# Column-tiled prep product for the SSM kernel matrix, with a delayed transpose and regrouped prep waits

A Trainium2 kernel in raw Bass, reviewed for correctness before it was run.

## The reference

~~~python
import math
import jax, jax.numpy as jnp
from jax import lax
import numpy as np
D_MODEL = 1024
BATCH = 1
SEQ = 256
DEPTH = 2
D_MIX = D_MODEL
SSM_WIDTH = D_MIX // 2
SSM_CH = 16
SSM_GROUPS = SSM_WIDTH // SSM_CH
SSM_STATE = 64
GM_WIDTH = D_MIX - SSM_WIDTH
GM_HEADS = 4
GM_HEAD_DIM = GM_WIDTH // GM_HEADS
GM_CHUNK = 128
D_FF = ((8 * D_MODEL // 3 + 127) // 128) * 128
IN_COLS = SSM_WIDTH + 2 * GM_WIDTH
EPS = 1e-6
DT_MIN = 1e-3
DT_MAX = 1e-1
kernel_name = "hybrid_s5_gmlp_macaron"
def rmsnorm(x, g):
    xf = x.astype(jnp.float32)
    y = xf * lax.rsqrt(jnp.mean(xf * xf, axis=-1, keepdims=True) + EPS)
    return (y * g.astype(jnp.float32)).astype(x.dtype)
def swiglu(h, w_in, w_out):
    gu = h @ w_in
    g, u = gu[..., :D_FF], gu[..., D_FF:]
    return (jax.nn.silu(g) * u) @ w_out
def s5_group(u, a_re, a_im, log_dt, b_re, b_im, c_re, c_im, d_skip, glu_w, glu_b):
    bsz, seq = u.shape[0], u.shape[1]
    f32 = jnp.float32
    ug = u.reshape(bsz, seq, SSM_GROUPS, SSM_CH).astype(f32)
    lam = lax.complex(a_re.astype(f32), a_im.astype(f32))
    dt = jnp.exp(log_dt.astype(f32))[:, None]
    lam_bar = jnp.exp(lam * dt)
    b_mat = lax.complex(b_re.astype(f32), b_im.astype(f32))
    b_bar = ((lam_bar - 1.0) / lam)[..., None] * b_mat
    bu = jnp.einsum('blgc,gpc->blgp', ug, b_bar)
    a_elems = jnp.broadcast_to(lam_bar, (seq, SSM_GROUPS, SSM_STATE))
    def combine(left, right):
        a_l, b_l = left
        a_r, b_r = right
        return a_r * a_l, a_r * b_l + b_r
    def scan_one(bu_b):
        _, h = lax.associative_scan(combine, (a_elems, bu_b), axis=0)
        return h
    h = jax.vmap(scan_one)(bu)
    c_mat = lax.complex(c_re.astype(f32), c_im.astype(f32))
    y = jnp.einsum('blgp,gcp->blgc', h, c_mat).real + d_skip.astype(f32) * ug
    y = jax.nn.gelu(y)
    z = jnp.einsum('blgc,gce->blge', y, glu_w.astype(f32)) + glu_b.astype(f32)
    out = z[..., :SSM_CH] * jax.nn.sigmoid(z[..., SSM_CH:])
    return out.reshape(bsz, seq, SSM_WIDTH).astype(u.dtype)
def gmlp_group(u, v, v_gain, w_s, b_s):
    bsz, seq = u.shape[0], u.shape[1]
    u = jax.nn.gelu(u)
    v = jax.nn.gelu(v).reshape(bsz, seq // GM_CHUNK, GM_CHUNK, GM_HEADS, GM_HEAD_DIM)
    v = rmsnorm(v, v_gain.reshape(GM_HEADS, GM_HEAD_DIM))
    mask = jnp.tril(jnp.ones((GM_CHUNK, GM_CHUNK), dtype=bool))
    ws = jnp.where(mask[None], w_s, jnp.zeros_like(w_s))
    s = jnp.einsum('hts,bnshd->bnthd', ws, v) + b_s.T[None, None, :, :, None]
    return u * s.reshape(bsz, seq, GM_WIDTH)
def setup_inputs(seed: int = 0) -> dict:
    key = jax.random.key(seed)
    ks = jax.random.split(key, 26)
    f32 = jnp.float32
    nrm = lambda k, shape, scale: scale * jax.random.normal(k, shape, f32)
    gain = lambda k, shape: 1.0 + 0.05 * jax.random.normal(k, shape, f32)
    n_idx = jnp.arange(SSM_STATE, dtype=f32)
    return {
        "x": jax.random.normal(ks[0], (BATCH, SEQ, D_MODEL), f32),
        "norm_ffn1": gain(ks[1], (DEPTH, D_MODEL)),
        "ffn1_w_in": nrm(ks[2], (DEPTH, D_MODEL, 2 * D_FF), D_MODEL ** -0.5),
        "ffn1_w_out": nrm(ks[3], (DEPTH, D_FF, D_MODEL), D_FF ** -0.5),
        "norm_mix": gain(ks[4], (DEPTH, D_MODEL)),
        "mix_w_in": nrm(ks[5], (DEPTH, D_MODEL, IN_COLS), D_MODEL ** -0.5),
        "ssm_a_re": -0.5 + nrm(ks[6], (DEPTH, SSM_GROUPS, SSM_STATE), 0.01),
        "ssm_a_im": math.pi * n_idx + nrm(ks[7], (DEPTH, SSM_GROUPS, SSM_STATE), 0.01),
        "ssm_log_dt": jax.random.uniform(ks[8], (DEPTH, SSM_GROUPS), f32,
                                         math.log(DT_MIN), math.log(DT_MAX)),
        "ssm_b_re": nrm(ks[9], (DEPTH, SSM_GROUPS, SSM_STATE, SSM_CH), (2 * SSM_CH) ** -0.5),
        "ssm_b_im": nrm(ks[10], (DEPTH, SSM_GROUPS, SSM_STATE, SSM_CH), (2 * SSM_CH) ** -0.5),
        "ssm_c_re": nrm(ks[11], (DEPTH, SSM_GROUPS, SSM_CH, SSM_STATE), (2 * SSM_STATE) ** -0.5),
        "ssm_c_im": nrm(ks[12], (DEPTH, SSM_GROUPS, SSM_CH, SSM_STATE), (2 * SSM_STATE) ** -0.5),
        "ssm_d": nrm(ks[13], (DEPTH, SSM_GROUPS, SSM_CH), 1.0),
        "ssm_glu_w": nrm(ks[14], (DEPTH, SSM_GROUPS, SSM_CH, 2 * SSM_CH), SSM_CH ** -0.5),
        "ssm_glu_b": nrm(ks[15], (DEPTH, SSM_GROUPS, 2 * SSM_CH), 0.02),
        "gm_v_gain": gain(ks[16], (DEPTH, GM_WIDTH)),
        "gm_w_s": nrm(ks[17], (DEPTH, GM_HEADS, GM_CHUNK, GM_CHUNK), 0.5 * GM_CHUNK ** -0.5),
        "gm_b_s": 1.0 + nrm(ks[18], (DEPTH, GM_HEADS, GM_CHUNK), 0.1),
        "gain_ssm_out": gain(ks[19], (DEPTH, SSM_WIDTH)),
        "gain_gm_out": gain(ks[20], (DEPTH, GM_WIDTH)),
        "mix_w_out": nrm(ks[21], (DEPTH, D_MIX, D_MODEL), D_MIX ** -0.5),
        "norm_ffn2": gain(ks[22], (DEPTH, D_MODEL)),
        "ffn2_w_in": nrm(ks[23], (DEPTH, D_MODEL, 2 * D_FF), D_MODEL ** -0.5),
        "ffn2_w_out": nrm(ks[24], (DEPTH, D_FF, D_MODEL), D_FF ** -0.5),
        "norm_final": gain(ks[25], (D_MODEL,)),
    }
def reference(x, norm_ffn1, ffn1_w_in, ffn1_w_out, norm_mix, mix_w_in,
              ssm_a_re, ssm_a_im, ssm_log_dt, ssm_b_re, ssm_b_im, ssm_c_re, ssm_c_im,
              ssm_d, ssm_glu_w, ssm_glu_b, gm_v_gain, gm_w_s, gm_b_s,
              gain_ssm_out, gain_gm_out, mix_w_out, norm_ffn2, ffn2_w_in, ffn2_w_out,
              norm_final):
    for l in range(DEPTH):
        x = x + 0.5 * swiglu(rmsnorm(x, norm_ffn1[l]), ffn1_w_in[l], ffn1_w_out[l])
        z = rmsnorm(x, norm_mix[l]) @ mix_w_in[l]
        u_ssm = z[..., :SSM_WIDTH]
        u_gm = z[..., SSM_WIDTH:SSM_WIDTH + GM_WIDTH]
        v_gm = z[..., SSM_WIDTH + GM_WIDTH:]
        y_ssm = s5_group(u_ssm, ssm_a_re[l], ssm_a_im[l], ssm_log_dt[l],
                         ssm_b_re[l], ssm_b_im[l], ssm_c_re[l], ssm_c_im[l],
                         ssm_d[l], ssm_glu_w[l], ssm_glu_b[l])
        y_gm = gmlp_group(u_gm, v_gm, gm_v_gain[l], gm_w_s[l], gm_b_s[l])
        y = jnp.concatenate([rmsnorm(y_ssm, gain_ssm_out[l]),
                             rmsnorm(y_gm, gain_gm_out[l])], axis=-1)
        x = x + y @ mix_w_out[l]
        x = x + 0.5 * swiglu(rmsnorm(x, norm_ffn2[l]), ffn2_w_in[l], ffn2_w_out[l])
    return rmsnorm(x, norm_final)
_drawn_inputs = setup_inputs
def setup_inputs(seed=0):
    import zlib
    import numpy as np
    out = dict(_drawn_inputs(seed))
    spreads = {}
    factors = {'ssm_a_re': 200.0,
     'ssm_glu_b': 2.83,
     'gm_v_gain': 5.142,
     'norm_ffn2': 2.919,
     'ssm_a_im': 26.688,
     'ssm_log_dt': 26.976,
     'ssm_b_re': 35.792,
     'ssm_b_im': 36.144,
     'ssm_c_re': 36.472,
     'ssm_c_im': 36.96}
    for name, (base, spread) in spreads.items():
        noise = np.random.default_rng([zlib.crc32(name.encode()), seed]).standard_normal(out[name].shape)
        drawn = base * np.exp(spread * noise) if base else spread * noise
        out[name] = __import__('jax').numpy.asarray(drawn.astype(out[name].dtype))
    for name, factor in factors.items():
        out[name] = (out[name] * factor).astype(out[name].dtype)
    return out
~~~

## The kernel before

This version passed the check below.

Parts that the change does not touch are left out, as marked.

~~~python
import math
from contextlib import ExitStack
import numpy as np
import concourse.bass as bass
from concourse import mybir
F32 = mybir.dt.float32
F32R = mybir.dt.float32r
I32 = mybir.dt.int32
ALU = mybir.AluOpType
ACT = mybir.ActivationFunctionType
AXX = mybir.AxisListType.X
DEPTH, L, D, P = 2, 256, 1024, 128
FF = 2816
KT = D // P
FT = FF // P
UB = FF // 256
G, CH, ST = 32, 16, 64
NQ = G // 2
T = 4
NC = L // T
HEADS = 4
EPS = 1e-6
RAW, RING = 3, 4
UP1, DN1 = 0, 4 * UB
IN, OUT = DN1 + FT, DN1 + FT + 12
UP2 = OUT + KT
DN2 = UP2 + 4 * UB
HALVES = DN2 + FT
UPS, DNS = (UP1, UP2), (DN1, DN2)
GAIN_OUT = 3 * KT * DEPTH
GAINS = GAIN_OUT + 2 * 4 * DEPTH
PREP = 7
LOADS, LATE = 8, 3
PREP_SMALL = (0, 0)
GROUP_AT = ((9, 14, 16, 18), (11, 14, 16, 18))
SLOT_GM, SLOT_SSM = (4, 5, 6, 7), (0, 1, 4, 5)
ACC_FFN1, ACC_GM, ACC_SSM, ACC_FFN2 = range(4)
def half(l, h):
    return l * HALVES + h
def residuals(l, a):
    return 4 * (4 * l + a)
def sums(l, a):
    return 3 * (4 * l + a)
def norm_no(l, i):
    return 3 * l + i
def banks_of_stages():
    roles, out = (0, 1, 2, 3), {}
    for l in range(DEPTH):
        for stage in ("ffn1", "mix", "ffn2"):
            out[l, stage] = roles
            c0, c1, t0, t1 = roles
            roles = (c1, c0, t0, t1) if stage == "mix" else (t1, c1, c0, t0)
    out[DEPTH, "end"] = roles
    return out
ROLES = banks_of_stages()
def build(nc, a, out):
    stack = ExitStack()
    with stack:
        def sb(name, shape, dt=F32):
            return stack.enter_context(nc.sbuf_tensor(name, shape, dt))
        def sem(name):
            return stack.enter_context(nc.semaphore(name))
        with ExitStack() as first_use:
            h_hi = first_use.enter_context(nc.sbuf_tensor("h_hi", [P, FT, L], F32R))
            h_lo = first_use.enter_context(nc.sbuf_tensor("h_lo", [P, FT, L], F32R))
# ... lines 66 to 73 left out
        with ExitStack() as first_use:
            bp = first_use.enter_context(nc.sbuf_tensor("bp", [P, 4, 2, 4, T, CH], F32))
            b_raw = first_use.enter_context(nc.sbuf_tensor("b_raw", [P, 2, NQ, CH], F32))
# ... lines 77 to 87 left out
        junk = [sil[:, t].rearrange("p h m -> p (h m)") for t in range(2)]
        cw = sb("cw", [P, 2, NQ, T + 1, 2, CH])
        eb = sb("eb", [P, NQ, 2, P])
        gfin = eb[:, 0:4].rearrange("p q r m -> p (q r m)")
        kt_w = sb("kt_w", [P, NQ, T, 32])
        cosn = sb("cosn", [P, NQ, NC])
        sinn = sb("sinn", [P, NQ, NC])
        decay = sb("decay", [P, NQ, NC])
        gw = sb("gw", [P, HEADS, 2, P])
        ws_raw = sb("ws_raw", [P, HEADS, P])
        ws_p = cosn[:].rearrange("p q n -> p (q n)")[:, 0:HEADS * P].rearrange("p (i s) -> p i s", i=HEADS)
        ws_t = ws_raw
        vgain = sb("vgain", [P, 512])
        ident = sb("ident", [P, P])
        neg_half = sb("neg_half", [P, 1])
        neg_one = sb("neg_one", [P, 1])
        gain_rows = ws_p[0:GAINS, 0, :]
        gains = sb("gains", [P, GAINS])
        ssq = sb("ssq", [P, 4])
        ms_c = sb("ms_c", [P, 2])
        rstd_c = sb("rstd_c", [P, 2])
        w1 = sb("w1", [P, 2, 4, T, 2, CH])
        m_sb = sb("m_sb", [P, NQ, 32])
        cd = bp[:, 0:2].rearrange("p a r b s c -> p (a r b s c)").rearrange(
            "p (e r q c) -> p e r q c", e=2, r=2, c=CH)
        pt1 = sb("pt1", [P, NQ * 32])
        pt2 = sb("pt2", [P, NQ * 32])
        spk = decay[0:16].rearrange("p q n -> p (q n)")[:, 0:4 * P].rearrange("p (i m) -> p i m", i=4)
        c_raw = pt1[:].rearrange("p (i q m) -> p i q m", i=2, q=2)
        sraw = sb("sraw", [16, 34])
        gb_raw = sb("gb_raw", [2 * HEADS, P])
        bs_raw = sb("bs_raw", [HEADS, P])
        bs_p = sb("bs_p", [HEADS, P])
        sv = sb("sv", [P, 76])
        sc = sb("sc", [P, 36, NQ])
        ki = sb("ki", [P, 2 * NQ], I32)
        vss = sb("vss", [P, 8])
        vms = sb("vms", [P, 8])
        vrs = sb("vrs", [P, 8])
        oss = sb("oss", [P, 2])
        oms = sb("oms", [P, 4])
        ors = sb("ors", [P, 4])
        bank = [stack.enter_context(nc.psum_tensor(f"bank{i}", [P, 512], F32)) for i in range(8)]
# ... lines 131 to 293 left out
        def _(pe):
# ... lines 295 to 328 left out
            def up_block(l, j, b):
                f = 2 * l + j
                pair = ROLES[l, stage_of(2 * j)][b % 2]
                if b > 1:
                    pe.wait_ge(hid_done, 2 * UB * f + 2 * (b - 2) + 2)
                for hh in range(4):
                    wide_half(l, 2 * j, UPS[j] + 4 * b + hh, hh, b == 0, pair)
# ... lines 336 to 339 left out
            def hidden_turn(l, j, b):
                f = 2 * l + j
                t0 = ROLES[l, stage_of(2 * j)][2]
                pe.wait_ge(hid_done, 2 * UB * f + 2 * b + 2)
                if b > 1:
                    pe.wait_ge(hlo_done, UB * f + b - 1)
                for ft in range(2):
                    for h in range(2):
                        c = ft * L + h * P
                        ins = nc.tensor.transpose(bank[2 * t0 + b % 2][:, c:c + P],
                                                  hid[:, b % 2, h, ft * P:ft * P + P], ident[:, :])
                ins.then_inc(hT_done, 1)
            def rows_part(s, a_hi, a_lo, pairs, first, last, parts):
                for c, h in parts:
                    tok = slice(h * P, h * P + P)
                    w = slice(c * 512, c * 512 + 512)
                    ins = three(bank[2 * pairs[c] + h][:, :], a_hi[:, tok], a_lo[:, tok],
                                w_hi[:, s, w], w_lo[:, s, w], first, last)
                return ins
            def rows_half(s, a_hi, a_lo, pairs, first, last):
                return rows_part(s, a_hi, a_lo, pairs, first, last, ((0, 0), (0, 1), (1, 0), (1, 1)))
            def last_rows(l, h, a_of, pairs, c, t, final):
                tok, w = slice(t * P, t * P + P), slice(c * 512, c * 512 + 512)
                for q in range(2):
                    s = half(l, h + q) % RING
                    a_hi, a_lo = a_of(q)
                    ins = three(bank[2 * pairs[c] + t][:, :], a_hi[:, tok], a_lo[:, tok],
                                w_hi[:, s, w], w_lo[:, s, w], False, q == 1)
                    if c and t:
                        ins.then_inc(half_done, 1)
                    elif q:
                        ins.then_inc(acc_done, 1)
            def stage_end(l, h, a_of, pairs, nxt):
                for q in range(2):
                    pe.wait_ge(lo_done, half(l, h + q) + 1)
                last_rows(l, h, a_of, pairs, 0, 0, nxt is None)
                if nxt is None:
                    last_rows(l, h, a_of, pairs, 1, 0, True)
                    last_rows(l, h, a_of, pairs, 0, 1, True)
                    last_rows(l, h, a_of, pairs, 1, 1, True)
                    return
                last_rows(l, h, a_of, pairs, 0, 1, False)
                x_turn(*nxt, 0, 0)
                last_rows(l, h, a_of, pairs, 1, 0, False)
                x_turn(*nxt, 0, 1)
                last_rows(l, h, a_of, pairs, 1, 1, False)
                x_turn(*nxt, 1, 0)
            def prep_small(p, o):
                pe.wait_ge(small_done, p * 2 + 1)
                for i in range(4):
                    nc.tensor.transpose(o[:, 16 * i:16 * i + 16], spk[:, i, :], ident[0:16, 0:16])
                nc.tensor.transpose(o[:, 64:72], gb_raw[:, :], ident[0:8, 0:8])
                nc.tensor.transpose(o[:, 72:76], bs_p[:, :], ident[0:4, 0:4]).then_inc(prep_mm, 1)
            def prep_c(p, o):
                pe.wait_ge(c_full, p * 128 + 128)
                for i in range(2):
                    for q8 in range(2):
                        ins = nc.tensor.transpose(o[:, (2 * i + q8) * P:(2 * i + q8 + 1) * P],
                                                  c_raw[:, i, q8, :], ident[:, :])
                ins.then_inc(prep_mm, 1)
            def prep_ws(p, o):
                pe.wait_ge(prep_ev, p * PREP + 1)
                pe.wait_ge(small_done, p * 2 + 2)
                for i in range(HEADS):
                    ins = nc.tensor.transpose(o[:, i * P:(i + 1) * P], ws_p[:, i, :], ident[:, :])
                ins.then_inc(prep_mm, 1)
            def prep_group(p, n, o_w, o_m):
                pe.wait_ge(prep_ev, p * PREP + 3 + n)
                pe.wait_ge(w1_done, p * 4 + n + 1)
                for k in range(2):
                    for q in range(4):
                        nc.tensor.transpose(o_w[k][:, q * P:(q + 1) * P],
                                            w1[:, k, q].rearrange("p s g c -> p (s g c)"), ident[:, :])
                for q in range(4):
                    for r in range(2):
                        ins = mm(o_m[:, q * 32:(q + 1) * 32],
                                 w1[:, r, q].rearrange("p s g c -> p (s g c)"),
                                 cw[:, r, n * 4 + q, 0, :, :].rearrange("p g c -> p (g c)"),
                                 start=r == 0, stop=r == 1)
                ins.then_inc(prep_mm, 1)
            def ffn(l, j):
                f = 2 * l + j
                c0, c1, t0, t1_ = ROLES[l, stage_of(2 * j)]
                for b in range(UB):
                    up_block(l, j, b)
                    if f < DEPTH:
                        if f == b == 0:
                            pe.wait_ge(gain_full, 16 * 4)
                            nc.tensor.transpose(bank[2 * t1_ + 1][:, 0:GAINS], gain_rows,
                                                ident[0:GAINS, 0:GAINS]).then_inc(gain_t, 1)
                        if f == 0 and b == 1:
                            pe.wait_ge(gain_done, 2)
                        if b == PREP_SMALL[f] + 1:
                            prep_c(f, bank[2 * t1_ + 1])
                        if b == 8:
                            prep_ws(f, bank[2 * t1_])
                pairs = (t1_, c1)
                if f < DEPTH:
                    pe.wait_ge(prep_ev, f * PREP + 3)
                pe.wait_ge(hid_done, 2 * UB * f + 2 * (UB - 2) + 2)
                for k in range(FT - 2):
                    h = DNS[j] + k
                    pe.wait_ge(hlo_done, UB * f + k // 2 + 1)
                    pe.wait_ge(lo_done, half(l, h) + 1)
                    rows_half(half(l, h) % RING, h_hi[:, k, :], h_lo[:, k, :], pairs, k == 0, False).then_inc(half_done, 1)
                    if k == 1:
                        hidden_turn(l, j, UB - 1)
                    if f < DEPTH and k in GROUP_AT[f]:
                        n = GROUP_AT[f].index(k)
                        if n == 0:
                            pe.wait_ge(hlo_done, UB * f + UB)
                        prep_group(f, n, (bank[2 * c0], bank[2 * c0 + 1]), bank[2 * t0])
                if f < DEPTH:
                    pe.wait_ge(prep_ev, f * PREP + PREP)
                pe.wait_ge(hlo_done, UB * f + UB)
                nxt = (l, 1) if j == 0 else (l + 1, 0) if l + 1 < DEPTH else None
                stage_end(l, DNS[j] + FT - 2, lambda q: (h_hi[:, FT - 2 + q, :], h_lo[:, FT - 2 + q, :]), pairs, nxt)
            def in_block(l, b, part):
                c0, c1, t0, t1_ = ROLES[l, "mix"]
                for hh in part:
                    wide_half(l, 1, IN + 4 * b + hh, hh, b == 0, (c0, c1, c0)[b])
            def mix(l):
                c0, c1, t0, t1_ = ROLES[l, "mix"]
                e = [[bank[2 * t + hf] for hf in range(2)] for t in (t0, t1_)]
                in_block(l, 0, range(4))
                in_block(l, 1, range(1))
                pe.wait_ge(u_done, l * 2 + 2)
                pe.wait_ge(prep_ev, l * PREP + PREP)
                for hf in range(2):
                    for r in range(2):
                        for q8 in range(8):
                            q = 8 * hf + q8
                            ins = mm(e[r][hf][:, q8 * NC:(q8 + 1) * NC], eb[:, q, r, :],
                                     u_blk[:, q].rearrange("p h n -> p (h n)"), start=True, stop=True)
                    ins.then_inc(e_done, 1)
                in_block(l, 1, range(1, 4))
                pe.wait_ge(zs_done, l * 2 + 2)
                in_block(l, 2, range(4))
                y = (bank[2 * t0], bank[2 * t0 + 1])
                def y_sum(hf, weights, rows, first, last):
                    for q8 in range(8):
                        q = 8 * hf + q8
                        ins = mm(y[hf][:, q8 * NC:(q8 + 1) * NC], weights(q), rows(q), start=first and q8 == 0,
                                 stop=last, skip_group_check=True)
                    return ins
                pe.wait_ge(rot_done, l * 8 + 8)
                pe.wait_ge(ktw_done, l * 10 + 10)
# ... lines 487 to 495 left out
                def y_states(hf):
# ... lines 497 to 500 left out
                    y_sum(hf, lambda q: cw[:, 1, q, 1:T + 1].rearrange("p j g c -> p (j g c)"),
                          lambda q: h_im[:, q, 0:NC], False, True).then_inc(y_done, 1)
                def y_turn(src, pair):
                    for i in range(HEADS):
# ... lines 505 to 512 left out
                y_states(1)
                def out_rows(k, tile, n, pairs, first, last):
                    h = OUT + k
                    pe.wait_ge(lo_done, half(l, h) + 1)
# ... lines 517 to 523 left out
                pe.wait_ge(yg_done, l * 2 + 2)
                rows_part(s, x_hi[:, 4, :], x_lo[:, 4, :], (t0, t1_), True, False, ((0, 1),)).then_inc(half_done, 1)
                out_rows(1, 5, 2, (t0, t1_), False, False).then_inc(half_done, 1)
                pe.wait_ge(ug_done, l * 2 + 2)
                pe.wait_ge(yt_done, l * 4 + 4)
                y_turn(ug, c0)
                out_rows(2, 6, 3, (t0, t1_), False, False).then_inc(half_done, 1)
                pe.wait_ge(gw_full, (l + 1) * 16 * 16)
                for i in range(HEADS):
# ... lines 533 to 540 left out
                for c in range(2):
                    for t in range(2):
                        tok, w = slice(t * P, t * P + P), slice(c * 512, c * 512 + 512)
                        ins = three(bank[2 * (t0, t1_)[c] + t][:, :], x_hi[:, 7, tok], x_lo[:, 7, tok],
                                    w_hi[:, s, w], w_lo[:, s, w], False, True)
                        ins.then_inc(half_done if c and t else acc_done, 1)
                pe.wait_ge(ylo_done, l * 8 + 8)
                for k in range(2):
                    out_rows(4 + k, SLOT_SSM[k], 5 + k, (c1, c0), k == 0, False).then_inc(half_done, 1)
                pe.wait_ge(x_done, residuals(l, ACC_GM) + 4)
                pe.wait_ge(oadd_done, l + 1)
# ... lines 552 to 561 left out
            nc.tensor.transpose(bank[0][:, 0:KT * DEPTH], gain_rows[0:KT * DEPTH],
                                ident[0:KT * DEPTH, 0:KT * DEPTH]).then_inc(gain_t, 1)
            x_turn(0, 0, 0, 0)
            x_turn(0, 0, 0, 1)
# ... lines 566 to 572 left out
        def _(act):
            A = nc.scalar.activation
            def split(l, h):
# ... lines 576 to 585 left out
                if n >= RING:
                    act.wait_ge(half_done, n - RING + 1)
                A(w_hi[:, n % RING, :], raw[:, s, (n % 2) * 1024:(n % 2) * 1024 + 1024], ACT.Copy).then_inc(hi_done, 1)
            def x_split(l, i, c):
                pair = ROLES[l, stage_of(i)][2 + c]
                for j in range(4):
                    k = 4 * c + j
                    act.wait_ge(xT_done, 4 * norm_no(l, i) + k // 2 + 1)
                    A(x_hi[:, k, :], turned(pair, j), ACT.Copy, scale=gain_of(l, i, k)).then_inc(xhi_done, 1)
            def squares(l, i, c, t):
                if l + i == 0:
                    act.wait_ge(x_full[c][t], 16 * T)
                else:
                    act.wait_ge(x_done, residuals(*came_from(l, i)) + (2 * t + c if l == DEPTH else 2 * c + t) + 1)
                if c:
                    act.wait_ge(sq_done, 4 * norm_no(l, i) + (2 * t if l == DEPTH else t) + 1)
                A(junk[t], x[:, t, c * 512:c * 512 + 512], ACT.Square, scale=1.0 / math.sqrt(D),
                  accum_out=ssq[:, 2 * c + t:2 * c + t + 1]).then_inc(sq_done, 1)
# ... lines 604 to 614 left out
            def gate(l, j, b):
# ... lines 616 to 620 left out
                if b > 1:
                    act.wait_ge(hid_done, 2 * UB * f + 2 * (b - 2) + 2)
                for t in range(2):
                    A(sil[:, b % 2, t, :], bank[2 * pair + t][:, 0:256], ACT.Silu,
                      scale=rstd_c[:, t:t + 1]).then_inc(sil_done, 1)
            def hidden_hi(l, j, b):
                t0 = ROLES[l, stage_of(2 * j)][2]
                act.wait_ge(hT_done, UB * (2 * l + j) + b + 1)
                A(h_hi[:, 2 * b:2 * b + 2, :].rearrange("p k c -> p (k c)"), bank[2 * t0 + b % 2][:, :],
                  ACT.Copy).then_inc(hhi_done, 1)
            def prep_small(p, o):
                act.wait_ge(prep_mm, p * PREP + 1)
                A(sv[:, :], o[:, 0:76], ACT.Copy).then_inc(prep_ev, 1)
            def prep_c(p, o):
                act.wait_ge(prep_mm, p * PREP + 2)
                A(cd[:, 0, 0].rearrange("p q c -> p (q c)"), o[:, 0:256], ACT.Copy)
                A(cd[:, 0, 1].rearrange("p q c -> p (q c)"), o[:, 256:512], ACT.Copy, scale=-1.0).then_inc(prep_ev, 1)
            def prep_ws(p, o):
                act.wait_ge(prep_mm, p * PREP + 3)
                A(ws_t[:].rearrange("p i (j n) -> p i j n", j=T),
                  o.rearrange("p (i n j) -> p i j n", i=HEADS, j=T), ACT.Copy).then_inc(prep_ev, 1)
            def prep_group(p, n, o_w, o_m):
                q = slice(n * 4, n * 4 + 4)
                act.wait_ge(prep_mm, p * PREP + 4 + n)
                for k in range(2):
                    A(eb[:, q, k, :], o_w[k].rearrange("p (q m) -> p q m", q=4), ACT.Copy)
                A(m_sb[:, q, :], o_m[:, 0:P].rearrange("p (q m) -> p q m", q=4), ACT.Copy).then_inc(prep_ev, 1)
            def ffn(l, j):
                f = 2 * l + j
                c0, c1, t0, t1_ = ROLES[l, stage_of(2 * j)]
                norm_in(l, 2 * j, UPS[j])
                for h in range(4, 4 * UB + FT + 2):
                    if h % 4 == 3 and 7 <= h < 7 + 4 * UB:
                        gate(l, j, (h - 7) // 4)
                    split(l, UPS[j] + h)
                    if h % 4 == 1 and 9 <= h < 9 + 4 * UB:
                        hidden_hi(l, j, (h - 9) // 4)
                    if f < DEPTH:
                        if f == 0 and h == 7:
                            act.wait_ge(gain_t, 2)
                            A(gains[:, KT * DEPTH:GAINS], bank[2 * t1_ + 1][:, KT * DEPTH:GAINS],
                              ACT.Copy).then_inc(gain_done, 1)
                        if h == 4 * PREP_SMALL[f] + 9:
                            prep_small(f, bank[2 * t1_])
                        if h == 4 * PREP_SMALL[f] + 11:
                            prep_c(f, bank[2 * t1_ + 1])
                        if h == 4 * 8 + 7:
                            prep_ws(f, bank[2 * t1_][:, :])
                        if h - 4 * UB - 3 in GROUP_AT[f]:
                            prep_group(f, GROUP_AT[f].index(h - 4 * UB - 3),
                                       (bank[2 * c0][:, :], bank[2 * c0 + 1][:, :]), bank[2 * t0])
            def mix(l):
                c0, c1, t0, t1_ = ROLES[l, "mix"]
                norm_in(l, 1, IN)
                for h in range(4, 7):
                    split(l, IN + h)
                act.wait_ge(rstd_done, norm_no(l, 1) + 1)
                act.wait_ge(half_done, half(l, IN + 3) + 1)
                for t in range(2):
                    A(zs(t), bank[2 * c0 + t][:, :], ACT.Copy, scale=rstd_c[:, t:t + 1]).then_inc(zs_done, 1)
                split(l, IN + 7)
                split(l, IN + 8)
                act.wait_ge(msb_done, l + 1)
                for j in range(T):
                    for s in range(j + 1):
                        r = 32 * (T - 1 - (j - s))
                        A(kt_w[32 * s:32 * s + 32, :, j, :], m_sb[r:r + 32, :, :], ACT.Copy).then_inc(ktw_done, 1)
                split(l, IN + 9)
                split(l, IN + 10)
# ... lines 690 to 707 left out
                for t in range(2):
                    A(ug[:, t, :], bank[2 * c0 + t][:, :], ACT.Gelu_apprx_tanh, scale=rstd_c[:, t:t + 1]).then_inc(ug_done, 1)
                split(l, OUT + 3)
                def y_gelu(hf):
# ... lines 712 to 715 left out
                for i in range(HEADS):
                    act.wait_ge(yT_done, l * 4 + i // 2 + 1)
                    A(x_hi[:, SLOT_GM[i], :], turned(t1_, i), ACT.Copy, scale=gain_out_of(l, 1, i)).then_inc(yhi_done, 1)
                y_gelu(1)
                for t in range(2):
# ... lines 721 to 723 left out
                for i in range(HEADS):
                    act.wait_ge(yT_done, l * 4 + 2 + i // 2 + 1)
                    A(by_channel(t2, i), turned(c0, i), ACT.Copy).then_inc(yc_done, 1)
                split(l, OUT + 6)
                for k in range(2):
                    act.wait_ge(z_done, l * 2 + k + 1)
                    for i in range(2 * k, 2 * k + 2):
                        A(by_channel(t3, i), turned(c0, i), ACT.Sigmoid, bias=sv[:, 68 + i:69 + i]).then_inc(sig_done, 1)
                    for i in range(2 * k, 2 * k + 2):
                        act.wait_ge(o_done, l * 4 + i + 1)
# ... lines 734 to 744 left out
            act.wait_ge(gain_t, 1)
            A(gains[:, 0:KT * DEPTH], bank[0][:, 0:KT * DEPTH], ACT.Copy).then_inc(gain_done, 1)
            act.wait_ge(gain_done, 1)
            split(0, 0)
# ... lines 749 to 760 left out
        def _(dve):
            TT, TS, STT = nc.vector.tensor_tensor, nc.vector.tensor_scalar, nc.vector.scalar_tensor_tensor
# ... lines 763 to 772 left out
            def residual(l, acc, pair, last_half, c, t, scale, final=False):
                if c and t:
                    dve.wait_ge(half_done, half(l, last_half) + 1)
                else:
                    dve.wait_ge(acc_done, sums(l, acc) + (2 * t + c if final else 2 * c + t) + 1)
                xb = x[:, t, c * 512:c * 512 + 512]
                STT(xb, bank[2 * pair + t][:, :], scale, xb, ALU.mult, ALU.add).then_inc(x_done, 1)
            def x_rest(l, i, k):
                pair = ROLES[l, stage_of(i)][2 + k // 4]
                dve.wait_ge(xhi_done, 8 * norm_no(l, i) + k // 2 * 2 + 2)
                STT(x_lo[:, k, :], turned(pair, k % 4), gain_of(l, i, k), x_hi[:, k, :].bitcast(F32),
                    ALU.mult, ALU.subtract).then_inc(xlo_done, 1)
            def mean(n, t0=0, t1=2):
                STT(ms_c[:, t0:t1], ssq[:, t0:t1], EPS, ssq[:, 2 + t0:2 + t1], ALU.add, ALU.add).then_inc(ms_done, 1)
            def norm_in(l, i, h, acc, scales, last_half):
                if l + i:
# ... lines 789 to 808 left out
            def hidden(l, j, b):
# ... lines 810 to 813 left out
                if b > 1:
                    dve.wait_ge(hT_done, UB * f + b - 1)
                for t in range(2):
                    dve.wait_ge(sil_done, 2 * UB * f + 2 * b + t + 1)
                    STT(hid[:, b % 2, t, :], bank[2 * pair + t][:, 256:512], rstd_c[:, t:t + 1], sil[:, b % 2, t, :],
                        ALU.mult, ALU.mult).then_inc(hid_done, 1)
            def hidden_lo(l, j, b):
                t0 = ROLES[l, stage_of(2 * j)][2]
                dve.wait_ge(hhi_done, UB * (2 * l + j) + b + 1)
                TT(h_lo[:, 2 * b:2 * b + 2, :].rearrange("p k c -> p (k c)"), bank[2 * t0 + b % 2][:, :],
                   h_hi[:, 2 * b:2 * b + 2, :].rearrange("p k c -> p (k c)").bitcast(F32),
# ... lines 825 to 836 left out
            def mix(l):
# ... lines 838 to 847 left out
                def turn_in(hf):
# ... lines 849 to 853 left out
                    TT(t2[:, q, :], e_im, cosn[:, q, :], ALU.mult).then_inc(rot_done, 1)
                    TT(h_re[:, q, 1:NC + 1], e_re, sinn[:, q, :], ALU.mult).then_inc(rot_done, 1)
                def scan(hf):
                    q = slice(8 * hf, 8 * hf + 8)
# ... lines 858 to 864 left out
                def turn_out(hf):
                    q = slice(8 * hf, 8 * hf + 8)
                    dve.wait_ge(scan_done, l * 4 + 2 * hf + 2)
                    TT(h_re[:, q, 1:NC + 1], t3[:, q, :], cosn[:, q, :], ALU.mult).then_inc(un_done, 1)
                    TT(t2[:, q, :], t1[:, q, :], sinn[:, q, :], ALU.mult).then_inc(un_done, 1)
                    TT(h_im[:, q, 1:NC + 1], t3[:, q, :], sinn[:, q, :], ALU.mult).then_inc(un_done, 1)
                    dve.wait_ge(un_done, l * 8 + 4 * hf + 3)
                    TT(t3[:, q, :], t1[:, q, :], cosn[:, q, :], ALU.mult).then_inc(un_done, 1)
                dve.wait_ge(u_done, l * 2 + 2)
                dve.wait_ge(tables_done, l + 1)
                dve.wait_ge(ku_done, l + 1)
                turn_in(0)
# ... lines 877 to 960 left out
        def _(pool):
            steps = [0]
            def link(ins):
                steps[0] += 1
                ins.then_inc(pool_chain, 1)
                pool.wait_ge(pool_chain, steps[0])
            def restart():
                steps[0] = 0
# ... lines 969 to 978 left out
            def norm(n):
                pool.wait_ge(ms_done, n + 1)
                inv_sqrt(rstd_c[:, :], ms_c[:, :], rstd_done)
            def cmul(o_re, o_im, a_re, a_im, b_re, b_im, u, v):
# ... lines 983 to 990 left out
            MAGIC = 12582912.0
# ... lines 992 to 1009 left out
            def prep_first(p):
                pool.wait_ge(small_full, p * (LOADS * 16) + LOADS * 16)
                copy(spk[:, 2, :].rearrange("q (g p) -> q g p", g=2), spread(sraw[:, 0:2], ST))
                for j in range(T):
# ... lines 1014 to 1017 left out
                ins.then_inc(small_done, 1)
                pool.wait_ge(gain_t, 2)
                link(nc.gpsimd.affine_select(out=ws_raw[:, :, :], in_=ws_raw[:, :, :],
                                             compare_op=ALU.is_ge, fill=0.0, base=0,
# ... lines 1022 to 1028 left out
            def prep_rest(p):
                pool.wait_ge(prep_ev, p * PREP + 1)
                are, aim = sv[:, 0:16], sv[:, 16:32]
                exp(S(0), sv[:, 32:48])
# ... lines 1033 to 1078 left out
                tt(S(32), S(32), S(33), ALU.mult)
                pool.wait_ge(prep_ev, p * PREP + 2)
                pool.wait_ge(late_full, p * (LATE * 16) + LATE * 16)
                lr, li, nli = spread(S(27), CH), spread(S(28), CH), spread(S(35), CH)
                u, v = (t_[:, 0:256].rearrange("p (q c) -> p q c", c=CH) for t_ in (pt1, pt2))
# ... lines 1084 to 1100 left out
                for s in (2, 1, 0):
                    cmul(bps(0, s), bps(1, s), four(lr), four(li), bps(0, s + 1), bps(1, s + 1), u4, v4)
                def make_tables(n, last):
                    if n == 1:
                        pool.wait_ge(prep_ev, p * PREP + 3)
                        link(nc.gpsimd.memset(cosn[:, :, 0:1], 1.0))
                        link(nc.gpsimd.memset(sinn[:, :, 0:1], 0.0))
                        copy(S(0), S(24))
                        copy(S(1), S(26))
                    while n < last:
# ... lines 1111 to 1113 left out
                        n *= 2
                        if n < NC:
                            cmul(S(2), S(3), S(0), S(1), S(0), S(1), S(5), S(6))
                            copy(S(0), S(2))
                            copy(S(1), S(3))
                    if n == NC:
                        copy(decay[:, :, :], spread(S(29), NC))
                        nc.gpsimd.memset(decay[:, :, 0:1], 0.0).then_inc(tables_done, 1)
                for i in range(4):
                    if i:
                        pool.wait_ge(prep_mm, p * PREP + 3 + i)
                    for g2 in range(2):
                        rows = slice(ST * g2, ST * g2 + ST)
                        dst = w1[rows, :, :, :, g2, :].rearrange("p r q s c -> p (r q s) c")
                        ins = nc.gpsimd.tensor_copy(dst, bp[rows, i].rearrange("p r q s c -> p (r q s) c"))
                        if g2:
                            ins.then_inc(w1_done, 1)
                            pool.wait_ge(w1_done, p * 4 + i + 1)
                        else:
                            link(ins)
                    if i == 0:
                        make_tables(1, 16)
                    elif i == 1:
                        make_tables(16, 32)
                pool.wait_ge(prep_ev, p * PREP + PREP)
                dg = pt1[96:128, :].rearrange("p (q c) -> p q c", c=32)
                tt(dg, ident[96:128, 96:128].unsqueeze(1).broadcast_to([32, NQ, 32]),
                   spread(sv[96:128, 48:64], 32), ALU.mult)
                nc.gpsimd.tensor_tensor(m_sb[96:128, :, :], m_sb[96:128, :, :], dg, ALU.add).then_inc(msb_done, 1)
                pool.wait_ge(msb_done, p + 1)
                make_tables(32, NC)
            def mix(l):
                c = slice(1, NC + 1)
                norm(norm_no(l, 1))
                pool.wait_ge(half_done, half(l, DN1 + FT - 1) + 1)
                link(nc.gpsimd.memset(h_re[:, :, 0:1], 0.0))
                nc.gpsimd.memset(h_im[:, :, 0:1], 0.0).then_inc(ku_done, 1)
                for hf in range(2):
                    q = slice(8 * hf, 8 * hf + 8)
                    pool.wait_ge(rot_done, l * 8 + 4 * hf + 2)
                    nc.gpsimd.tensor_tensor(t1[:, q, :], t1[:, q, :], t3[:, q, :], ALU.add).then_inc(turn_done, 1)
                    pool.wait_ge(rot_done, l * 8 + 4 * hf + 4)
                    nc.gpsimd.tensor_tensor(t2[:, q, :], t2[:, q, :], h_re[:, q, c], ALU.subtract).then_inc(turn_done, 1)
                def state(hf):
                    q = slice(8 * hf, 8 * hf + 8)
                    pool.wait_ge(un_done, l * 8 + 4 * hf + 2)
                    nc.gpsimd.tensor_tensor(h_re[:, q, c], h_re[:, q, c], t2[:, q, :], ALU.subtract).then_inc(re_done, 1)
                    pool.wait_ge(un_done, l * 8 + 4 * hf + 4)
                    nc.gpsimd.tensor_tensor(h_im[:, q, c], h_im[:, q, c], t3[:, q, :], ALU.add).then_inc(im_done, 1)
                state(0)
                pool.wait_ge(vsq_done, l + 1)
                for t in range(2):
                    nc.gpsimd.tensor_tensor(vg[:, t, :], vg[:, t, :], vgain[:, :], ALU.mult).then_inc(vgm_done, 1)
                pool.wait_ge(vms_done, l + 1)
                inv_sqrt(vrs[:, :], vms[:, :], vrs_done)
                state(1)
                pool.wait_ge(oms_done, l * 2 + 1)
                inv_sqrt(ors[:, 0:2], oms[:, 0:2], ors_done)
                pool.wait_ge(osq_done, l + 1)
                tt(vn[:, 0, :], vn[:, 0, :], vn[:, 1, :], ALU.add)
                nc.gpsimd.tensor_tensor(vn[:, 0, 0:L], vn[:, 0, 0:L], vn[:, 0, L:2 * L], ALU.add).then_inc(oadd_done, 1)
                pool.wait_ge(oms_done, l * 2 + 2)
                inv_sqrt(ors[:, 2:4], oms[:, 2:4], ors_done)
                if l + 1 < DEPTH:
# ... lines 1178 to 1199 left out
            mix(1)
            pool.wait_ge(ms_done, 3 * DEPTH + 1)
            inv_sqrt(rstd_c[:, 0:1], ms_c[:, 0:1], rstd_done)
            pool.wait_ge(ms_done, 3 * DEPTH + 2)
            inv_sqrt(rstd_c[:, 1:2], ms_c[:, 1:2], rstd_done)
_INS = ["x", "norm_ffn1", "ffn1_w_in", "ffn1_w_out", "norm_mix", "mix_w_in", "ssm_a_re", "ssm_a_im", "ssm_log_dt",
        "ssm_b_re", "ssm_b_im", "ssm_c_re", "ssm_c_im", "ssm_d", "ssm_glu_w", "ssm_glu_b", "gm_v_gain", "gm_w_s",
        "gm_b_s", "gain_ssm_out", "gain_gm_out", "mix_w_out", "norm_ffn2", "ffn2_w_in", "ffn2_w_out", "norm_final"]
def kernel(**inputs):
# ... lines 1209 to 1212 left out
    aps = {n: nc.dram_tensor(f"in_{n}", arrays[f"in_{n}"].shape, F32, kind="ExternalInput").ap() for n in _INS}
    out = nc.dram_tensor("out", (1, L, D), F32, kind="ExternalOutput").ap()
# ... lines 1215 to 1218 left out
~~~

## The change

The per-group SSM product that fills `m_sb` is turned round: `cw` becomes the 32-column stationary operand and `w1` the 128-column moving one. Four pairs then occupy the four column tiles of the array and write the four quadrants of one PSUM bank. The result goes to a new buffer `m_raw` and is transposed back on the tensor engine one group later, so `m_sb` keeps its layout. An eighth prep step finishes the last group, the wait before the end of the FFN is split and moved next to the turns that reuse the banks, and the last table doubling moves ahead of the wait for `m_sb`.

~~~diff
--- before.py
+++ after.py
@@ -28,9 +28,9 @@
 HALVES = DN2 + FT
 UPS, DNS = (UP1, UP2), (DN1, DN2)
 GAIN_OUT = 3 * KT * DEPTH
 GAINS = GAIN_OUT + 2 * 4 * DEPTH
-PREP = 7
+PREP = 8
 LOADS, LATE = 8, 3
 PREP_SMALL = (0, 0)
 GROUP_AT = ((9, 14, 16, 18), (11, 14, 16, 18))
 SLOT_GM, SLOT_SSM = (4, 5, 6, 7), (0, 1, 4, 5)
@@ -107,8 +107,9 @@
         ms_c = sb("ms_c", [P, 2])
         rstd_c = sb("rstd_c", [P, 2])
         w1 = sb("w1", [P, 2, 4, T, 2, CH])
         m_sb = sb("m_sb", [P, NQ, 32])
+        m_raw = sb("m_raw", [P, P])
         cd = bp[:, 0:2].rearrange("p a r b s c -> p (a r b s c)").rearrange(
             "p (e r q c) -> p e r q c", e=2, r=2, c=CH)
         pt1 = sb("pt1", [P, NQ * 32])
         pt2 = sb("pt2", [P, NQ * 32])
@@ -368,9 +369,9 @@
                     if c and t:
                         ins.then_inc(half_done, 1)
                     elif q:
                         ins.then_inc(acc_done, 1)
-            def stage_end(l, h, a_of, pairs, nxt):
+            def stage_end(l, h, a_of, pairs, nxt, prep=None):
                 for q in range(2):
                     pe.wait_ge(lo_done, half(l, h + q) + 1)
                 last_rows(l, h, a_of, pairs, 0, 0, nxt is None)
                 if nxt is None:
@@ -378,12 +379,16 @@
                     last_rows(l, h, a_of, pairs, 0, 1, True)
                     last_rows(l, h, a_of, pairs, 1, 1, True)
                     return
                 last_rows(l, h, a_of, pairs, 0, 1, False)
+                if prep is not None:
+                    pe.wait_ge(prep_ev, prep * PREP + PREP - 1)
                 x_turn(*nxt, 0, 0)
                 last_rows(l, h, a_of, pairs, 1, 0, False)
                 x_turn(*nxt, 0, 1)
                 last_rows(l, h, a_of, pairs, 1, 1, False)
+                if prep is not None:
+                    pe.wait_ge(prep_ev, prep * PREP + PREP)
                 x_turn(*nxt, 1, 0)
             def prep_small(p, o):
                 pe.wait_ge(small_done, p * 2 + 1)
                 for i in range(4):
@@ -402,21 +407,25 @@
                 pe.wait_ge(small_done, p * 2 + 2)
                 for i in range(HEADS):
                     ins = nc.tensor.transpose(o[:, i * P:(i + 1) * P], ws_p[:, i, :], ident[:, :])
                 ins.then_inc(prep_mm, 1)
-            def prep_group(p, n, o_w, o_m):
+            def m_turn(o_m):
+                return nc.tensor.transpose(o_m[:, 0:P], m_raw[:, :], ident[:, :])
+            def prep_group(p, n, o_w, o_x, o_m):
                 pe.wait_ge(prep_ev, p * PREP + 3 + n)
+                if n:
+                    m_turn(o_m)
                 pe.wait_ge(w1_done, p * 4 + n + 1)
                 for k in range(2):
                     for q in range(4):
                         nc.tensor.transpose(o_w[k][:, q * P:(q + 1) * P],
                                             w1[:, k, q].rearrange("p s g c -> p (s g c)"), ident[:, :])
-                for q in range(4):
-                    for r in range(2):
-                        ins = mm(o_m[:, q * 32:(q + 1) * 32],
+                for r in range(2):
+                    for q in range(4):
+                        ins = mm(o_x[32 * q:32 * q + 32, 0:P],
+                                 cw[:, r, n * 4 + q, 0, :, :].rearrange("p g c -> p (g c)"),
                                  w1[:, r, q].rearrange("p s g c -> p (s g c)"),
-                                 cw[:, r, n * 4 + q, 0, :, :].rearrange("p g c -> p (g c)"),
-                                 start=r == 0, stop=r == 1)
+                                 start=r == 0, stop=r == 1, tile_position=(0, 32 * q))
                 ins.then_inc(prep_mm, 1)
             def ffn(l, j):
                 f = 2 * l + j
                 c0, c1, t0, t1_ = ROLES[l, stage_of(2 * j)]
@@ -447,14 +456,16 @@
                     if f < DEPTH and k in GROUP_AT[f]:
                         n = GROUP_AT[f].index(k)
                         if n == 0:
                             pe.wait_ge(hlo_done, UB * f + UB)
-                        prep_group(f, n, (bank[2 * c0], bank[2 * c0 + 1]), bank[2 * t0])
-                if f < DEPTH:
-                    pe.wait_ge(prep_ev, f * PREP + PREP)
+                        prep_group(f, n, (bank[2 * c0], bank[2 * c0 + 1]), bank[2 * t0 + 1], bank[2 * t0])
+                    if f < DEPTH and k == FT - 3:
+                        pe.wait_ge(prep_ev, f * PREP + PREP - 1)
+                        m_turn(bank[2 * t0]).then_inc(prep_mm, 1)
                 pe.wait_ge(hlo_done, UB * f + UB)
                 nxt = (l, 1) if j == 0 else (l + 1, 0) if l + 1 < DEPTH else None
-                stage_end(l, DNS[j] + FT - 2, lambda q: (h_hi[:, FT - 2 + q, :], h_lo[:, FT - 2 + q, :]), pairs, nxt)
+                stage_end(l, DNS[j] + FT - 2, lambda q: (h_hi[:, FT - 2 + q, :], h_lo[:, FT - 2 + q, :]), pairs, nxt,
+                          f if f < DEPTH else None)
             def in_block(l, b, part):
                 c0, c1, t0, t1_ = ROLES[l, "mix"]
                 for hh in part:
                     wide_half(l, 1, IN + 4 * b + hh, hh, b == 0, (c0, c1, c0)[b])
@@ -638,14 +649,18 @@
             def prep_ws(p, o):
                 act.wait_ge(prep_mm, p * PREP + 3)
                 A(ws_t[:].rearrange("p i (j n) -> p i j n", j=T),
                   o.rearrange("p (i n j) -> p i j n", i=HEADS, j=T), ACT.Copy).then_inc(prep_ev, 1)
-            def prep_group(p, n, o_w, o_m):
+            def m_copy(n, o_m):
+                return A(m_sb[:, n * 4:n * 4 + 4, :], o_m[:, 0:P].rearrange("p (q m) -> p q m", q=4), ACT.Copy)
+            def prep_group(p, n, o_w, o_x, o_m):
                 q = slice(n * 4, n * 4 + 4)
                 act.wait_ge(prep_mm, p * PREP + 4 + n)
                 for k in range(2):
                     A(eb[:, q, k, :], o_w[k].rearrange("p (q m) -> p q m", q=4), ACT.Copy)
-                A(m_sb[:, q, :], o_m[:, 0:P].rearrange("p (q m) -> p q m", q=4), ACT.Copy).then_inc(prep_ev, 1)
+                if n:
+                    m_copy(n - 1, o_m)
+                A(m_raw[:, :], o_x[:, 0:P], ACT.Copy).then_inc(prep_ev, 1)
             def ffn(l, j):
                 f = 2 * l + j
                 c0, c1, t0, t1_ = ROLES[l, stage_of(2 * j)]
                 norm_in(l, 2 * j, UPS[j])
@@ -667,9 +682,12 @@
                         if h == 4 * 8 + 7:
                             prep_ws(f, bank[2 * t1_][:, :])
                         if h - 4 * UB - 3 in GROUP_AT[f]:
                             prep_group(f, GROUP_AT[f].index(h - 4 * UB - 3),
-                                       (bank[2 * c0][:, :], bank[2 * c0 + 1][:, :]), bank[2 * t0])
+                                       (bank[2 * c0][:, :], bank[2 * c0 + 1][:, :]), bank[2 * t0 + 1], bank[2 * t0])
+                        if h - 4 * UB - 3 == FT - 3:
+                            act.wait_ge(prep_mm, f * PREP + PREP)
+                            m_copy(3, bank[2 * t0]).then_inc(prep_ev, 1)
             def mix(l):
                 c0, c1, t0, t1_ = ROLES[l, "mix"]
                 norm_in(l, 1, IN)
                 for h in range(4, 7):
@@ -1134,15 +1152,16 @@
                     if i == 0:
                         make_tables(1, 16)
                     elif i == 1:
                         make_tables(16, 32)
+                make_tables(32, NC)
+                pool.wait_ge(tables_done, p + 1)
                 pool.wait_ge(prep_ev, p * PREP + PREP)
                 dg = pt1[96:128, :].rearrange("p (q c) -> p q c", c=32)
                 tt(dg, ident[96:128, 96:128].unsqueeze(1).broadcast_to([32, NQ, 32]),
                    spread(sv[96:128, 48:64], 32), ALU.mult)
                 nc.gpsimd.tensor_tensor(m_sb[96:128, :, :], m_sb[96:128, :, :], dg, ALU.add).then_inc(msb_done, 1)
                 pool.wait_ge(msb_done, p + 1)
-                make_tables(32, NC)
             def mix(l):
                 c = slice(1, NC + 1)
                 norm(norm_no(l, 1))
                 pool.wait_ge(half_done, half(l, DN1 + FT - 1) + 1)
~~~

## The check

The check is the build for the chip, then a run in the instruction-level simulator with its race detector on. The run must end, and the outputs must be finite and agree with the reference within bounds. The ways it can end:

A. it passes
B. a data race: two accesses to the same memory (SBUF, PSUM or DRAM) that nothing orders, a PSUM bank conflict among them
C. a semaphore race: a wait that different increments can meet, or an increment or clear that is not ordered with a wait and can change what the wait sees
D. deadlock or hang: instructions wait on each other for ever, whether the build finds the cycle, the simulator stops, or the run times out
E. NaN or inf turns up in an output or on the way
F. wrong values: finite, but they differ from the reference by more than the check allows
G. a read of memory that was never written or still holds another tile's data, or an access out of bounds
H. the build refuses the kernel: no space, an operand or instruction that the hardware rules do not allow, or a check of the builder such as low-precision accumulation
I. the chip stops the program with an error

## The review, before the run

**Semaphore counts.** Per prep, `prep_mm` gets one increment each from small, c and ws, four from the groups, and one from the new `m_turn(bank[2 * t0]).then_inc(prep_mm, 1)`. That is 8. `prep_ev` has the matching 8 on ScalarE, and `PREP = 8` scales the visible waits. Pool's `p * PREP + 3 + i` still means that group i-1 has finished reading `w1`.

**Trip check, FT = 22, UB = 11.**
- The PE loop ends at k = 19 = `FT - 3`, so the extra turn is reached once, after group 3 at k = 18.
- ScalarE serves group 3 at h = 65 and the final copy at h = 66, inside `range(4, 68)`.

**Deadlock.**
- `split` at 65 needs half 61 (k = 17) done, and `split` at 66 needs half 62 (k = 18). Both precede the PE's wait for `prep_ev` 7 and its final turn.
- `split` at 67 needs half 63 (k = 19), which is issued before that turn.
- `stage_end` first needs the lo parts of halves 64 and 65, which ScalarE has already split. It then needs `prep_ev` 8 from h = 66.
- Pool waits for `prep_ev` 8 before the next norm, and nothing on that path needs the next norm. No cycle was found.

**`m_raw`.** ScalarE writes it in group n after `prep_mm` 4+n. That increment follows the PE's `m_turn` of group n-1's data in PE order. The PE reads it after `prep_ev` 3+n (7 for the last). Write-after-read and read-after-write are both closed.

**`bank[2*t0]` (o_m).** The turn in group n waits for `prep_ev` 3+n, which follows `m_copy(n-2)` in ScalarE order. The last turn waits for 7, after `m_copy(2)`. The hidden turn that used this bank is closed by `hlo_done >= UB * f + UB` at n = 0.

**`bank[2*t0+1]` (o_x).** Its last hidden user is b = 9, covered by the same wait. Each rewrite waits for the earlier copy into `m_raw`.

**Removed wait before `stage_end`.**
- `last_rows` writes pairs t1 and c1, while prep's open banks are c0 and t0.
- The next roles are `(t1, c1, c0, t0)`, so `x_turn(*nxt, 0, ·)` reuses c0, guarded by `prep_ev` 7.
- `x_turn(*nxt, 1, 0)` reuses t0, guarded by `prep_ev` 8.

**Layout.** `o_x` row 32q + (g,c) and column (s,g,c) transpose to column 32q + (g,c), exactly the earlier `o_m`. All 128 × 128 elements are written before ScalarE reads them, so there is no uninitialised read.

**Accumulation.** With `r` outermost, four groups are open in one bank. Each covers its own 32 partitions, and the Trainium skill's PSUM page says a first matmul clears bits per bank × quadrant, so the r = 1 adds find their bits set. The operands are plain F32. `tile_position=(0, 32 * q)` agrees with operand partition 0 and output partition 32q, as the TensorE page requires.

**Pool reorder.**
- `make_tables(32, NC)` reads S values left by `make_tables(16, 32)`, and the `w1` copies do not touch them.
- Its `decay` write follows the PE's old read of `spk`. `cosn` was freed by `prep_ev` 3.
- The unlinked memset is closed by `pool.wait_ge(tables_done, p + 1)` before `dg` uses `pt1`.
- `dg` changes `m_sb` only after all four `m_copy` calls. ScalarE reads `m_sb` for `kt_w` after `msb_done`.

**Least trust.** The four interleaved open groups without `skip_group_check` deserve the least, should the group check be coarser than a quadrant. Next is an omitted DMA wait that takes `tables_done` as the end of `pt1` use, because `dg` now follows it. DVE also waits for `ku_done`, issued after `msb_done`, so waits derived from the scan stay safe. Space is the third: `m_raw` adds 512 bytes per partition to a full SBUF, and a count of the visible tensors comes to about 227,000 of 229,376 bytes.

Chances: A 0.80, B 0.05, C 0.01, D 0.02, E 0.01, F 0.03, G 0.01, H 0.06, I 0.01.

Forecast: A

## The result

The version passed the check. It also gave the right result on a Trainium2 chip.

## An earlier try

An earlier version of this change failed with a data race:

~~~text
RaceCondition: Serialization hazard (Pool instruction with Q7 core 6 writing SBUF partitions 96-111 then Pool instruction with Q7 core 0 writing SBUF partitions 96-111): the earlier instruction is Pool instruction #278 and engine Pool is only synchronized with Pool instructions through #277 when the current instruction issues; two Q7 cores both reading, or both writing, the same 16 SBUF partitions at the same time can corrupt data and hang the Pool engine (seen on trn2 hardware). Make the Pool engine wait for the earlier instruction's completion before it issues the current one.
Earlier instruction:
I-8810 :  PL Memset wait:S[pool_chain]>=257 out=[dt.float32@decay_set:[[1024, 128], [64, 16]]] mode=Const constant=0  update:S[tables_done]++1
Current instruction:
I-8812 :  PL TensorTensor wait:S[prep_ev]>=8 out=[dt.float32@pt1_set+49152:[[512, 32], [1, 512]]] in=[dt.float32@ident_set+12384:[[128, 32], [0, 16], [1, 32]], dt.float32@sv_set+7344:[[76, 32], [1, 16], [0, 32]]] op=AluOpType.mult  update:S[pool_chain]++1
~~~

From that version to this one:

~~~diff
--- before.py
+++ after.py
@@ -1148,18 +1148,19 @@
                             ins.then_inc(w1_done, 1)
                             pool.wait_ge(w1_done, p * 4 + i + 1)
                         else:
                             link(ins)
                     if i == 0:
                         make_tables(1, 16)
                     elif i == 1:
                         make_tables(16, 32)
                 make_tables(32, NC)
+                pool.wait_ge(tables_done, p + 1)
                 pool.wait_ge(prep_ev, p * PREP + PREP)
                 dg = pt1[96:128, :].rearrange("p (q c) -> p q c", c=32)
                 tt(dg, ident[96:128, 96:128].unsqueeze(1).broadcast_to([32, NQ, 32]),
                    spread(sv[96:128, 48:64], 32), ALU.mult)
                 nc.gpsimd.tensor_tensor(m_sb[96:128, :, :], m_sb[96:128, :, :], dg, ALU.add).then_inc(msb_done, 1)
                 pool.wait_ge(msb_done, p + 1)
             def mix(l):
                 c = slice(1, NC + 1)
                 norm(norm_no(l, 1))
~~~

## Why

**The Pool order decides most, and a run shows it.** `make_tables(32, NC)` now stands before the work on `m_sb`. It ends with `nc.gpsimd.memset(decay[:, :, 0:1], 0.0).then_inc(tables_done, 1)`. That memset raises `tables_done`, not `pool_chain`, so no `link` waits for it.

The next Pool instruction is the multiply into `dg`, on partitions 96 to 127. In the earlier try only `prep_ev` was awaited between the two. Its wait of 8 is `p * PREP + PREP` with p = 0, the first prep.

The two instructions write different bytes, `decay` and `pt1`. The tool still refused them: it put core 6 on partitions 96-111 for the full-height memset and core 0 on the same partitions for the 32-partition multiply. Adding `pool.wait_ge(tables_done, p + 1)` is the whole difference between the failing try and the passing version. In the version before, the tables came last, so this memset did not stand directly before `dg`.

The remaining places rest on reading, together with the pass. No run with any of those waits left out is shown.

**Four open groups in one bank.** With `for r in range(2)` outermost, all four `start` matmuls precede the four that add. Each output is `o_x[32 * q:32 * q + 32, 0:P]`, a quadrant of its own. The Trainium skill's page "PSUM — Partial Sum Buffer" says a first matmul clears the written-bits of the bank only in the quadrants it writes. Four outputs side by side in columns of the same quadrants, in this loop order, would have lost the r = 0 terms of all but the last of them (not run).

**Layout.** The product is transposed against the old one, and the transpose of `m_raw` restores it. Row 32q + (g,c) of `o_x` becomes column 32q + (g,c) of `o_m`, which `m_copy` splits as before.

**`m_raw` and its two banks.**
- In group n, from group 1 on, the PE waits for `prep_ev` 3+n, then reads `m_raw` in `m_turn`, then refills `o_x`.
- In the same groups ScalarE waits for `prep_mm` 4+n, runs `m_copy(n - 1, o_m)`, and then overwrites `m_raw`.
- The last turn waits for `PREP - 1` = 7, reached by group 3's copy into `m_raw`. Waiting for 6 would have allowed a read of `m_raw` before that copy (not run).

**Bank reuse at the end of the FFN.** The old full wait before `stage_end` is gone. The down projection accumulates in `(t1_, c1)`, so its last rows touch no bank of the prep groups. The next stage's roles are `(t1, c1, c0, t0)`.
- `x_turn(*nxt, 0, 0)` writes old c0, which ScalarE has emptied into `eb` by `prep_ev` 7.
- `x_turn(*nxt, 1, 0)` writes old t0, emptied by `m_copy(3, bank[2 * t0])` at 8. With the second wait left out, nothing printed in `stage_end` would order this turn after that copy (not run; `x_turn` itself is in omitted lines).

**Counts and progress.**
- Both `prep_mm` and `prep_ev` gain one increment per prep, and `PREP = 8` moves every visible wait together.
- With FT = 22 and UB = 11, the PE's last turn is at k = 19 and ScalarE's last copy at h = 66.
- Before it blocks on `prep_mm` 8, ScalarE has split halves up to 66. Of the halves, the PE needs those up to 63 to reach that turn, and 64 and 65 in `stage_end`. So neither waits for the other in a ring.

**What is not settled.** No timing is shown, so whether the column tiles run faster is open. Waits inside the omitted lines can be judged only by the pass.

## On a chip

A simulator pass leaves open whether the real written-bits follow quadrants when four column tiles accumulate in one bank; the Trainium skill's page "PSUM — Partial Sum Buffer" measured that rule on trn2, and the right result on the chip agrees with it. That one result does not prove that every ordering holds under other timing.

## The review in hindsight

The forecast was right. The step that decided it was "The unlinked memset is closed by `pool.wait_ge(tables_done, p + 1)`", the very line that separates the failing try from this version. The reason given, "before `dg` uses `pt1`", is incomplete: the memset writes `decay`, so the bytes never meet. The hazard lies in which Q7 cores write partitions 96-111.

The ranking of least trust put the PSUM groups first, for a doubt about the group check that no printed line could settle and that the pass answered. It then named "an omitted DMA wait", which no printed line shows. The Pool hand-over, the only place shown to fail, was passed in one line.

The space figure, "about 227,000 of 229,376 bytes", cannot be recounted, since many allocations are in omitted lines. Its ceiling is also the raw 224 KiB. The Trainium skill's page "SBUF — State Buffer" gives about 208 KiB usable, so the two together would have predicted a refusal. The build accepted the kernel.

## What to carry to other kernels

When Pool instructions change places, look at each one that raises a semaphore outside the usual chain and find the wait before the next Pool instruction. Compare partition ranges as well as bytes: a full-height instruction followed by one that starts at partition 96 was refused though the two wrote different tensors. When accumulation groups that each begin with their own `start` matmul are interleaved in one PSUM bank, check that each has its own 32-partition quadrants.
